# A change to a kernel

A Trainium2 kernel in raw Bass. Each change is traced through the code before it is run; then its result is given, and at the end why.

## The inputs

From the reference program:

~~~python
D_MODEL = 2048
BATCH = 1
SEQ = 256
DEPTH = 1
CHUNK = 64
D_MIX = D_MODEL
NORM_EPS = 1e-6
DSA_WIDTH = D_MIX // 2
DSA_HEAD_DIM = 128
DSA_HEADS = DSA_WIDTH // DSA_HEAD_DIM
IDX_HEADS = 16
IDX_DIM = 64
TOPK_MAX = 256
ROPE_THETA = 10000.0
RWKV_WIDTH = D_MIX - DSA_WIDTH
RWKV_HEAD_DIM = 64
RWKV_HEADS = RWKV_WIDTH // RWKV_HEAD_DIM
DECAY_LORA = 64
AICL_LORA = 64
GATE_LORA = 160
GN_EPS = 64e-5
N_GROUPS = 4
EXPERTS_PER_GROUP = 4
N_EXPERTS = N_GROUPS * EXPERTS_PER_GROUP
TOP_K_IN_GROUP = 2
D_EXPERT = 512
DSA_SPLITS = (DSA_WIDTH, DSA_WIDTH, DSA_WIDTH, IDX_HEADS * IDX_DIM, IDX_DIM, IDX_HEADS)
RWKV_SPLITS = (RWKV_WIDTH, DECAY_LORA, RWKV_WIDTH, RWKV_WIDTH, AICL_LORA, GATE_LORA)
DSA_COLS = sum(DSA_SPLITS)
RWKV_COLS = sum(RWKV_SPLITS)
IN_COLS = DSA_COLS + RWKV_COLS
DEPTH_2 = 2
HEAD_DIM = 128
EPS = 1e-6
DN_QK_HEADS = 8
DN_V_HEADS = 16
DN_DK = 128
DN_DV = 128
DN_CONV = 4
DN_CHUNK = 64
SW_HEADS = 8
SW_PATTERNS = ((128, 1), (512, 4), (2048, 16))
def setup_inputs(seed=0):
    out = dict(first_inputs(seed))
    for name, value in second_inputs(seed + 1).items():
        if name != "x":
            out[name + "_2"] = value
    return out
def setup_inputs(seed=0):
    import zlib
    import numpy as np
    out = dict(_drawn_inputs(seed))
    spreads = {}
    factors = {'q_gain': 4.986,
     'k_gain': 6.255,
     'k_k': 21.787,
     'ln_x_w': 12.994,
     'ln_x_b': 27.634,
     'b_route_group': 8.0,
     'b_route_expert': 23.059,
     'g_ffn': 4.313,
     'dn_norm_w_2': 23.272,
     'norm_w_2': 2.985}
    for name, (base, spread) in spreads.items():
        noise = np.random.default_rng([zlib.crc32(name.encode()), seed]).standard_normal(out[name].shape)
        drawn = base * np.exp(spread * noise) if base else spread * noise
        out[name] = __import__('jax').numpy.asarray(drawn.astype(out[name].dtype))
    for name, factor in factors.items():
        out[name] = (out[name] * factor).astype(out[name].dtype)
    return out
~~~

## The kernel

This version passes the check below. Parts that the changes do not touch are left out, as marked.

~~~python
import numpy as np
import concourse.bass as bass
from concourse import mybir
from concourse.alu_op_type import AluOpType as ALU
from contextlib import ExitStack
F32 = mybir.dt.float32
F32R = mybir.dt.float32r
ACT = mybir.ActivationFunctionType
AX = mybir.AxisListType.X
P = 128
S = 256
D = 2048
KT = D // P
NT = S // P
UNIT = 16
SUB = 8
RING = 3
NEXP, NGRP, EPG, DEXP = 16, 4, 4, 512
DSA_H, IDX_H, RWKV_P, DN_H, SW_H = 8, 16, 8, 8, 8
# ... lines 20 to 25 left out
U_PRO = 0
U_RW0 = U_PRO + 4 + IDX_H // 2
U_T1 = U_RW0 + 6
U_WOUT = U_T1 + 6 * RWKV_P - 6
U_MOE = U_WOUT + KT
U_AB = U_MOE + 12 * NEXP
# ... lines 32 to 35 left out
U_SOUT = U_SC + 96
# ... lines 37 to 42 stand in the diff
        mid = [("G", e + 1), ("D", e), ("U", e + 1)]
# ... lines 44 to 47 left out
DRAM_AT = {"G": 0, "U": 4, "D": 8}
# ... lines 49 to 60 left out
def _columns(parts):
    at, out = 0, {}
# ... lines 63 to 69 left out
def program(nc, stream, x_in, vecs_in, c0_in, c1_in, c2_in, lora_in, route_in, rbias_in, out):
    ctx = ExitStack()
    with ctx:
        def sb(name, shape, dt=F32):
            return ctx.enter_context(nc.sbuf_tensor(name, shape, dt))
        sems = {}
        def sem(name):
            if name not in sems:
                sems[name] = ctx.enter_context(nc.semaphore(name))
            return sems[name]
# ... lines 80 to 84 left out
        h_hi, h_lo = h_both[:, 0, :, :], h_both[:, 1, :, :]
        y_both = sb("y_both", [P, 2, 24, S], F32R)
        y_hi, y_lo = y_both[:, 0, :, :], y_both[:, 1, :, :]
# ... lines 88 to 96 left out
        gp = ctx.enter_context(nc.psum_tensor("gp", [P, 3, 512], F32))
        pm = ctx.enter_context(nc.psum_tensor("pm", [P, 5, 512], F32))
        def con(name):
            for table, t in ((C0, c0), (C1, c12), (C2, c12)):
                if name in table:
                    at, width = table[name]
# ... lines 103 to 108 left out
        def areas(start, parts):
            at, got = start, []
# ... lines 111 to 127 left out
        s_sub = sem("s_sub")
        s_evac = [sem(f"s_evac{k}") for k in range(3)]
        s_dv, s_ac = sem("s_dv_chain"), sem("s_ac_chain")
        s_zero = sem("s_zero")
        s_yhi, s_y = sem("s_yhi"), sem("s_y")
        def plus(ev, *more):
            return [a + b for a, b in zip(ev, more)]
# ... lines 135 to 149 stand in the diff
            with eng.Fori(0, n) as i:
                body(i)
        class Chain:
            def __init__(self, eng, s):
                self.eng, self.s, self.base, self.k, self.at = eng, s, 0, 0, None
            def link(self, ins):
                self.k += 1
                ins.then_inc(self.s, 1)
                self.eng.wait_ge(self.s, self.base + self.k if self.at is None else self.at + self.k)
            def loop(self, n, links, body):
                start = self.base + self.k
                with self.eng.Fori(0, n) as i:
                    self.at, self.k = start + links * i, 0
                    body(i)
                    assert self.k == links, self.k
                self.at, self.k, self.base = None, 0, start + links * n
            def turn(self, links, body, i):
                k = self.k
                body(i)
                assert self.k - k == links, self.k - k
# ... lines 170 to 178 left out
        (r_Y,), r_end = areas(r_end, [(4, P)])
# ... lines 180 to 184 left out
        r_Al = [r_al0, r_al1]
# ... lines 186 to 242 left out
        def _(sp):
# ... lines 244 to 247 left out
            def load(sub, src):
                sp.wait_ge(s_lo, sub - SLOTS + 1)
# ... lines 250 to 252 left out
                sp.dma_start(o, src).then_inc(s_stage[sub % SLOTS], 16)
            def loads(first, end):
                turns = (end - first) // SLOTS
                with sp.Fori(0, turns) as t:
                    for k in range(SLOTS):
                        sp.wait_ge(s_lo, SLOTS * t + (first - SLOTS + k + 1))
                        sp.dma_start(stage[:, (first + k) % SLOTS, :],
                                     half_of(RING * t + (first + k) // 2, (first + k) % 2)).then_inc(s_stage[(first + k) % SLOTS], 16)
                for sub in range(first + turns * SLOTS, end):
                    load(sub, half_of(sub // 2, sub % 2))
            for sub in range(SLOTS):
                sp.dma_start(stage[:, sub, :], half_of(sub // 2, sub % 2)).then_inc(s_stage[sub], 16)
            loads(SLOTS, 2 * U_MOE)
            group = [None] * NGRP
            for n, (kind, e) in enumerate(MOE):
# ... lines 268 to 271 left out
                at = group[j] + (U_MOE + 12 * (e % EPG) + DRAM_AT[kind])
# ... lines 273 to 291 left out
        def _(pool):
# ... lines 293 to 316 left out
            def rwkv(p, last=False):
                pool.wait_ge(sem("s_rw_A"), p + 1)
                level_masks(r_A, r_Al, p)
                if not last:
                    pool.dma_start(r_lora, lora_in[p + 1]).then_inc(sem("s_rw_lw"), 16)
# ... lines 322 to 346 left out
        def _(pe):
            T = nc.tensor
            def half(out_ap, sub, i, step, hi, lo, kts, first, last, tiles=(0, SUB)):
                slot = sub % RING
                if tiles[0] == 0:
                    pe.wait_ge(s_lo, sub + 1 + step * i)
                for t in range(*tiles):
                    w = slice(t * P, (t + 1) * P)
                    o, k = out_ap[t] if isinstance(out_ap, list) else out_ap, kts[t]
                    T.matmul(o, w_hi[:, slot, w], hi[:, k, :], start=first[t], stop=False)
                    T.matmul(o, w_hi[:, slot, w], lo[:, k, :], start=False, stop=False)
                    ins = T.matmul(o, w_lo[:, slot, w], hi[:, k, :], start=False, stop=last[t])
                if tiles[1] == SUB:
                    ins.then_inc(s_sub, 1)
            def unit(k, u, i, step, hi, lo):
                for hf_ in range(2):
                    half(gp[:, k, 0:S], 2 * u + hf_, i, 2 * step, hi, lo, [SUB * hf_ + t for t in range(SUB)],
                         [hf_ == 0 and t == 0 for t in range(SUB)], [hf_ == 1 and t == SUB - 1 for t in range(SUB)])
            def feed(n, i, u0, per, ev, tiles=(0, SUB)):
                j = n // 2
                k, first = j % 3, n % 2 == 0
                if first and tiles[0] == 0:
                    pe.wait_ge(s_evac[k], ev[k] + per // 3 * i + j // 3)
                half(gp[:, k, 0:S], 2 * u0 + n, i, 2 * per, h_hi, h_lo, [SUB * (n % 2) + t for t in range(SUB)],
                     [first and t == 0 for t in range(SUB)], [not first and t == SUB - 1 for t in range(SUB)], tiles)
            def norm_sum(n):
                pe.wait_ge(sem("s_acc"), ACC[n + 1])
                T.matmul(pm[:, 4, 0:S], ones[:, :], n_rs, start=True, stop=False)
                for k in range(SUMMED[n], KT):
                    pe.wait_ge(sem("s_sq"), KT * n + k + 1)
                    ins = T.matmul(pm[:, 4, 0:S], ones[:, :], hf[:, k, :], start=False, stop=k == KT - 1)
                ins.then_inc(sem("s_nsum"), 1)
            def first_unit(k, u, n):
                for hf_ in range(2):
                    pe.wait_ge(sem("s_hlo"), 4 * n + 2 * hf_ + 2)
# ... lines 382 to 441 left out
            for b in range(IDX_H // 2 + 6):
                u = 4 + b
                pe.wait_ge(s_evac[u % 3], u // 3)
                for hf_ in range(2):
                    half(gp[:, u % 3, 0:S], 2 * (U_PRO + u) + hf_, 0, 0, h_hi, h_lo, [SUB * hf_ + t for t in range(SUB)],
                         [hf_ == 0 and t == 0 for t in range(SUB)], [hf_ == 1 and t == SUB - 1 for t in range(SUB)])
# ... lines 448 to 455 stand in the diff
                if lv == 1:
# ... lines 457 to 478 left out
            def rwkv(p, last=False):
# ... lines 480 to 485 left out
# ... lines 486 to 497 stand in the diff
# ... lines 498 to 507 left out
                for hd in range(2):
# ... lines 509 to 512 left out
                    for c in range(NT):
                        cols = slice(c * P, (c + 1) * P)
                        T.matmul(pm[:, bank, c * P:(c + 1) * P], r_bt[rows, cols], r_rt[rows, cols], start=True, stop=True)
# ... lines 516 to 521 stand in the diff
                    if lv == 1:
                        pe.wait_ge(sem("s_rw_R"), 2 * p + 2)
                inverse(r_Al, r_X, r_Y, r_T, p, between, lambda lv: dsa(lv, p))
                pe.wait_ge(s_sy, 7 * p + 7)
                for c in range(NT):
# ... lines 527 to 535 left out
                    if c == 0:
                        pe.wait_ge(s_y, Y_T1 + 2 * p + 1)
# ... lines 538 to 559 left out
                transposes([(pm[:, 2, c * P:(c + 1) * P], r_X[:, c, :]) for c in range(NT)], sem("s_rw_yT"))
                feed1(11, p, last)
# ... lines 562 to 586 stand in the diff
                    pe.wait_ge(sem("s_hf"), 4 + kt // 4 + 1)
                ins = T.matmul(pm[0:20, 1, 0:S], route[:, kt, :], hf[:, kt, :], start=kt == 0, stop=kt == KT - 1)
            ins.then_inc(s_rt_pe, 1)
            htok_bank = [gp[:, 0, :], gp[:, 1, :], gp[:, 2, :], pm[:, 4, :], pm[:, 0, :], pm[:, 3, :], pm[:, 0, :], pm[:, 3, :]]
# ... lines 591 to 615 left out
            def down(u, banks):
                for hf_ in range(2):
                    sub = 2 * u + hf_
                    pe.wait_ge(s_lo, sub + 1)
# ... lines 620 to 626 left out
                    ins.then_inc(s_sub, 1)
            def packed(u, out_ap, src_hi, src_lo, k0, first, last):
                for hf_ in range(2):
                    sub = 2 * u + hf_
                    pe.wait_ge(s_lo, sub + 1)
# ... lines 632 to 637 left out
                    ins.then_inc(s_sub, 1)
# ... lines 639 to 686 left out
            def scatter_last(d):
                pe.wait_ge(sem("s_yg"), 9 + d)
                banks = ((gp[:, 0, :], gp[:, 1, :]), (gp[:, 2, :], pm[:, 4, :]), (pm[:, 0, :], pm[:, 1, :]),
# ... lines 690 to 692 left out
            def turned(e):
                pe.wait_ge(sem("s_me_up"), e + 1)
                pe.wait_ge(sem("s_me_he"), e)
                transposes([(gp[:, 1, k * P:(k + 1) * P], hef[:, k * P:(k + 1) * P]) for k in range(4)], sem("s_me_tr"))
# ... lines 697 to 862 left out
            def project(u0, ev, n, y_all):
                def turn(i, first=False):
                    for b in range(2):
                        pe.wait_ge(s_evac[b], ev[b] + i)
                        for s_ in range(3):
                            if first and b == 0 and s_ == 2:
                                pe.wait_ge(s_y, y_all)
                            half(gp[:, b, 0:S], 2 * u0 + 3 * b + s_, i, 6, y_hi, y_lo, [SUB * s_ + t for t in range(SUB)],
                                 [s_ == 0 and t == 0 for t in range(SUB)], [s_ == 2 and t == SUB - 1 for t in range(SUB)])
# ... lines 872 to 874 left out
            pe.wait_ge(s_y, Y_SC - 1)
# ... lines 876 to 885 left out
            pe.wait_ge(s_y, Y_SC + 16)
            project(U_SOUT, EV_SOUT, 4, Y_SC + 24)
        @block.scalar
        def _(act):
            A = nc.scalar
            chain = Chain(act, s_ac)
            def split(sub, i=0, step=0, end=N_SUBS):
                if isinstance(i, int) and sub + step * i >= end:
                    return
                slot, k = sub % RING, sub % SLOTS
                act.wait_ge(s_stage[k], 16 * (sub // SLOTS + 1) + 16 * (step // SLOTS) * i)
                if sub >= RING:
                    act.wait_ge(s_sub, sub - RING + 1 + step * i)
                A.activation(w_hi[:, slot, :], stage[:, k, :], ACT.Copy).then_inc(s_hi, 1)
            def ahead(u, i=0, step=0, end=N_SUBS):
                split(2 * u + RING, i, 2 * step, end)
                split(2 * u + RING + 1, i, 2 * step, end)
            def feed(n, i, u0, per):
                split(2 * u0 + n + 2, i, 2 * per)
            def done(u, i=0, step=0):
                act.wait_ge(s_sub, 2 * u + 2 + 2 * step * i)
# ... lines 907 to 910 left out
            def square(k, n=1):
                A.activation(hf[:, bass.ds(k, n), :], x[:, bass.ds(k, n), :], ACT.Square).then_inc(sem("s_sq"), n)
# ... lines 913 to 917 left out
            def norm(n, last=False):
# ... lines 919 to 921 left out
                for q in range(4):
                    act.wait_ge(sem("s_hf"), 4 * n + q + 1)
                    A.activation(h_hi[:, 4 * q:4 * q + 4, :], hf[:, 4 * q:4 * q + 4, :], ACT.Copy).then_inc(sem("s_hhi"), 1)
# ... lines 925 to 936 left out
            for j in range(4):
# ... lines 938 to 940 left out
                A.activation(o, gp[:, j % 3, 0:S], ACT.Copy).then_inc(s_evac[j % 3], 1)
# ... lines 942 to 954 left out
            for b in range(IDX_H // 2):
# ... lines 956 to 960 left out
                A.activation(qraw[:, b % 2, :], gp[:, u % 3, 0:S], ACT.Copy).then_inc(s_evac[u % 3], 1)
                if b:
                    relus(b - 1)
            def next1(j):
                return r_raw[:, j, 1:S + 1] if j < 3 else d_raw[:, j - 3, :]
            for j in range(6):
                if j < 5:
                    ahead(U_RW0 + j)
                else:
                    split(2 * (U_RW0 + j) + RING)
                done(U_RW0 + j)
                A.activation(next1(j), gp[:, j % 3, 0:S], ACT.Copy).then_inc(s_evac[j % 3], 1)
# ... lines 973 to 985 stand in the diff
                    for qt in range(NT):
                        A.activation(d_pr[:, qt, :], d_lg[:, qt, :], ACT.Exp, bias=d_nm[:, qt:qt + 1],
                                     accum_out=d_sum[:, qt:qt + 1]).then_inc(sem("s_ds_ex"), 1)
                if lv == 6:
                    act.wait_ge(sem("s_at_pT"), i + 1)
                    A.activation(d_pT.rearrange("p a b -> p (a b)"), pm[:, 3, :], ACT.Copy).then_inc(sem("s_at_pTo"), 1)
                    act.wait_ge(sem("s_at_o"), i + 1)
                    A.activation(y_hi[:, i, :], pm[:, 4, 0:S], ACT.Copy).then_inc(s_yhi, 1)
            def solver(Tt, it, between, after=None):
                for lv in range(1, 7):
                    act.wait_ge(s_t1, 7 * it + lv + 1)
                    A.activation(Tt.rearrange("p a b -> p (a b)"), pm[:, 0, :], ACT.Copy).then_inc(s_t1o, 1)
                    between(lv)
                    if after is not None:
# ... lines 1000 to 1009 stand in the diff
                chain.link(A.activation(r_a, pm[:, 1, 0:S], ACT.Exp, scale=-1.0, bias=vec("a0", p)))
                chain.link(A.activation(r_gates, r_gates, ACT.Ln, bias=1.0))
# ... lines 1012 to 1017 left out
                feed1(2, p, last)
# ... lines 1019 to 1023 left out
# ... lines 1024 to 1030 stand in the diff
                    act.wait_ge(sem("s_rw_mA"), 2 * p + hd + 1)
                    ins = A.activation(r_A[:, 2 * hd:2 * hd + 2, :].rearrange("p a b -> p (a b)"), pm[:, hd, 0:S], ACT.Copy)
                ins.then_inc(sem("s_rw_A"), 1)
# ... lines 1034 to 1042 stand in the diff
                    A.activation(r_U[:, c, :], pm[:, 4, c * P:(c + 1) * P], ACT.Copy).then_inc(sem("s_rw_U"), 1)
                    feed1(9 + c, p, last)
                act.wait_ge(sem("s_rw_my"), p + 1)
                A.activation(r_X[:, 0:2, :].rearrange("p a b -> p (a b)"), pm[:, 1, 0:S], ACT.Copy).then_inc(sem("s_rw_yt"), 1)
# ... lines 1047 to 1052 stand in the diff
                A.activation(r_tmp, pm[:, 4, 0:S], ACT.Ln, scale=1.0 / 64, bias=eps[:, 1:2]).then_inc(sem("s_ho_rv"), 1)
                act.wait_ge(sem("s_ho_rv"), p + 1)
# ... lines 1055 to 1077 stand in the diff
                A.activation(h_hi[:, 4 * q:4 * q + 4, :], hf[:, 4 * q:4 * q + 4, :], ACT.Copy).then_inc(sem("s_hhi"), 1)
            def token_rows(b):
                act.wait_ge(s_rt_pe, RT_PE[f"rows{b}"])
                bank = (gp[:, 0, :], gp[:, 1, :], gp[:, 2, :], pm[:, 4, :], pm[:, 0, :], pm[:, 3, :], pm[:, 0, :], pm[:, 3, :])[b]
# ... lines 1082 to 1111 left out
            for n, (kind, e) in enumerate(MOE):
                j = e // EPG - 1
                after = MOE[n - 1] if n else None
                for q in range(4):
                    ahead(U_MOE + 4 * n + q)
                    if kind == "G" and q == 3:
                        if e:
                            act.wait_ge(sem("s_me_up"), e)
                        if e < DENSE:
                            A.activation(sg, gp[:, 0:2, :].rearrange("p a b -> p (a b)"), ACT.Silu).then_inc(sem("s_me_sg"), 1)
                        else:
                            A.activation(sg[:, 0:512], gp[:, 0, :], ACT.Silu).then_inc(sem("s_me_sg"), 1)
# ... lines 1124 to 1134 left out
                    if (kind == "G" and q == 2 and e > DENSE) or (kind, e, q) == ("D", NEXP - 2, 2):
                        e_ = e - 1 if kind == "G" else NEXP - 1
                        act.wait_ge(sem("s_me_tr"), e_ - DENSE + 1)
                        A.activation(hes_hi[:, e_ % 2, :, :].rearrange("p b c -> p (b c)"), gp[:, 1, :], ACT.Copy).then_inc(sem("s_me_hhi"), 1)
# ... lines 1139 to 1155 left out
            A.activation(ab, gp[:, 0, 0:S], ACT.Copy).then_inc(s_evac[0], 1)
# ... lines 1157 to 1166 left out
            for j in range(6):
# ... lines 1168 to 1175 left out
                A.activation(o, gp[:, j % 3, 0:S], ACT.Copy).then_inc(s_evac[j % 3], 1)
            act.wait_ge(sem("s_ab_tokg"), 1)
            A.activation(egt, gtok[:, :, 0:16], ACT.Exp).then_inc(sem("s_ab_eg"), 1)
            def take2(j, i):
# ... lines 1180 to 1184 left out
                A.activation(o, gp[:, j % 3, 0:S], ACT.Copy).then_inc(s_evac[j % 3], 1)
# ... lines 1186 to 1190 left out
            def delta(i, last=False):
                act.wait_ge(s_y, Y_T2 + 2 * i)
# ... lines 1193 to 1268 left out
            def project(u0, ev):
                def turn(i):
                    for j in range(3):
                        ahead(u0 + j, i, 3)
                        if j:
                            act.wait_ge(s_evac[j - 1], ev[j - 1] + 1 + i)
                            square(2 * i + j - 1)
# ... lines 1276 to 1299 left out
        def _(dve):
            V = nc.vector
            chain = Chain(dve, s_dv)
            link = chain.link
            def split(sub, i=0, step=0, end=N_SUBS):
                if isinstance(i, int) and sub + step * i >= end:
                    return
                slot = sub % RING
                dve.wait_ge(s_hi, sub + 1 + step * i)
                V.tensor_tensor(w_lo[:, slot, :], stage[:, sub % SLOTS, :], w_hi[:, slot, :].bitcast(F32),
                                ALU.subtract).then_inc(s_lo, 1)
            def ahead(u, i=0, step=0, end=N_SUBS):
                split(2 * u + RING, i, 2 * step, end)
                split(2 * u + RING + 1, i, 2 * step, end)
            def feed(n, i, u0, per):
                split(2 * u0 + n + 2, i, 2 * per)
            def lower(lo, hi, full, s):
                V.tensor_tensor(lo, full, hi.bitcast(F32), ALU.subtract).then_inc(s, 1)
            def norm(n, gain, last=False):
# ... lines 1319 to 1324 left out
                def lowered(q):
                    dve.wait_ge(sem("s_hhi"), 4 * n + q + 1)
                    lower(h_lo[:, 4 * q:4 * q + 4, :], h_hi[:, 4 * q:4 * q + 4, :], hf[:, 4 * q:4 * q + 4, :], sem("s_hlo"))
# ... lines 1328 to 1407 left out
            for r in range(TOPK // 8):
                if r < 4:
                    ahead(U_RW0 + 1 + r)
                elif r == 4:
                    split(2 * (U_RW0 + 1 + r) + RING)
# ... lines 1413 to 1416 left out
            V.tensor_scalar(notsel, isc, MARK, BIG, ALU.not_equal, ALU.mult).then_inc(s_y, 1)
# ... lines 1418 to 1424 stand in the diff
                    V.tensor_tensor(d_t1, d_qn, bc(con("cos_q"), 2), ALU.mult)
                    link(V.tensor_tensor(d_t2, pm[:, 3, :].rearrange("p (a b) -> p a b", a=2), bc(con("sin_q"), 2), ALU.mult))
                    V.tensor_tensor(d_qk, d_t1, d_t2, ALU.add).then_inc(sem("s_at_qk"), 1)
                    dve.wait_ge(sem("s_at_vT"), i + 1)
                    V.tensor_copy(d_v.rearrange("p a b -> p (a b)"), pm[:, 4, 0:S]).then_inc(sem("s_at_v"), 1)
                if lv == 3:
                    dve.wait_ge(sem("s_ds_sc"), i + 1)
                    link(V.scalar_tensor_tensor(d_lg.rearrange("p a b -> p (a b)"), pm[:, 4, :], float(P ** -0.5),
                                                notsel.rearrange("p a b -> p (a b)"), ALU.mult, ALU.subtract))
                    V.reduce_max(d_nm, d_lg, AX, negate=True).then_inc(sem("s_at_nm"), 1)
                if lv == 5:
                    dve.wait_ge(sem("s_ds_ex"), NT * i + NT)
                    link(V.reciprocal(d_sum, d_sum))
                    for qt in range(NT):
                        ins = V.tensor_scalar(d_pr[:, qt, :], d_pr[:, qt, :], d_sum[:, qt:qt + 1], None, ALU.mult)
                    ins.then_inc(sem("s_at_pr"), 1)
                if lv == 6:
                    dve.wait_ge(s_yhi, Y_T1 + 2 * i)
                    lower(y_lo[:, i, :], y_hi[:, i, :], pm[:, 4, 0:S], s_y)
            def solver(Al, X, Y, it, between, after=None):
                dve.wait_ge(s_t1, 7 * it + 1)
                V.tensor_tensor(Y, pm[:, 0, :].rearrange("p (a b) -> p a b", a=4), bc(ident, 4), ALU.add).then_inc(s_sy, 1)
                V.tensor_tensor(X, Al[0], bc(ident, 4), ALU.add).then_inc(s_sx, 1)
                for lv in range(1, 7):
                    between(lv)
                    dve.wait_ge(s_sy, 7 * it + lv)
                    dve.wait_ge(s_dy, 6 * it + lv)
                    V.tensor_tensor(Y, Y, pm[:, 1, :].rearrange("p (a b) -> p a b", a=4), ALU.add).then_inc(s_sy, 1)
                    if lv < 6:
                        dve.wait_ge(s_sx, 6 * it + lv)
                        dve.wait_ge(s_dx, 5 * it + lv)
                        V.tensor_tensor(X, X, pm[:, 2, :].rearrange("p (a b) -> p a b", a=4), ALU.add).then_inc(s_sx, 1)
                    if after is not None:
# ... lines 1458 to 1464 stand in the diff
                                                 ALU.mult, ALU.add)
                link(ins)
                kk, kp, rk = r_D[:, 0, :], r_D[:, 1, :], r_D[:, 2, :]
                link(V.tensor_scalar(kk, r_mix[:, 1, :], vec("k_k", p), None, ALU.mult))
# ... lines 1469 to 1474 stand in the diff
                link(V.tensor_scalar(r_lw, r_lw, -float(np.exp(-0.5)), None, ALU.mult))
# ... lines 1476 to 1483 left out
                                          ALU.add)
# ... lines 1485 to 1496 stand in the diff
                V.tensor_tensor(r_bt, r_tmp, r_Pi, ALU.mult)
                V.tensor_tensor(r_kt, kp, r_Pi, ALU.mult)
# ... lines 1499 to 1504 stand in the diff
                                          bc(con("strict"), 2), ALU.mult)
# ... lines 1506 to 1511 left out
                dve.wait_ge(sem("s_qk_rs"), p + 1)
# ... lines 1513 to 1519 stand in the diff
                    rows = slice(64 * hd, 64 * hd + 64)
                    ins = V.tensor_scalar(r_S[rows, rows], pm[rows, 0, rows], r_sc[rows, :], None, ALU.mult)
                ins.then_inc(sem("s_rw_S"), 1)
                feed1(9, p, last)
                feed1(10, p, last)
                y_, yc = r_X[:, 2:4, :].rearrange("p a b -> p (a b)"), r_Y[:, 0:2, :].rearrange("p a b -> p (a b)")
                dve.wait_ge(sem("s_rw_yTo"), p + 1)
# ... lines 1527 to 1532 stand in the diff
                link(V.scalar_tensor_tensor(r_sq, r_sq, vec("lnb", p), rk, ALU.add, ALU.add))
# ... lines 1534 to 1552 stand in the diff
            V.memset(w16e, -1.0)
# ... lines 1554 to 1556 left out
            for kt in range(KT):
# ... lines 1558 to 1561 left out
            def lowered(q):
                dve.wait_ge(sem("s_hhi"), 4 + q + 1)
                lower(h_lo[:, 4 * q:4 * q + 4, :], h_hi[:, 4 * q:4 * q + 4, :], hf[:, 4 * q:4 * q + 4, :], sem("s_hlo"))
# ... lines 1565 to 1637 left out
            def scattered(n, kt, bank):
                dve.wait_ge(sem("s_sct"), n + 1)
                xs = x[:, kt:kt + 2, :].rearrange("p a b -> p (a b)")
                V.tensor_tensor(xs, xs, bank, ALU.add).then_inc(sem("s_xs"), 1)
            last_bank = (gp[:, 0, :], gp[:, 1, :], gp[:, 2, :], pm[:, 4, :], pm[:, 0, :], pm[:, 1, :], pm[:, 2, :], pm[:, 3, :])
            for n, (kind, e) in enumerate(MOE):
                j = e // EPG - 1
                after = MOE[n - 1] if n else None
                for q in range(4):
                    ahead(U_MOE + 4 * n + q)
                    if kind == "U" and q == 3:
# ... lines 1649 to 1651 left out
                        dve.wait_ge(s_sub, 2 * (U_MOE + 4 * n + 3) + 2)
# ... lines 1653 to 1676 left out
                    if kind == "D" and e < DENSE:
                        xs = x[:, 4 * q:4 * q + 4, :]
# ... lines 1679 to 1818 left out
            def swa(i, last=False):
# ... lines 1820 to 1848 left out
                dve.wait_ge(sem("s_at_o"), DSA_H + i + 1)
                V.tensor_tensor(w_yf, w_z, pm[:, 0, 0:S], ALU.mult).then_inc(sem("s_yf"), 1)
                dve.wait_ge(s_yhi, Y_T2 + 2 * i + 1)
# ... lines 1852 to 1860 left out
            def project(u0):
                def turn(i):
                    for s_ in range(6):
                        split(2 * u0 + RING + s_, i, 6)
                        if s_ % 3 == 2:
                            b = s_ // 3
                            dve.wait_ge(s_sub, 2 * u0 + s_ + 1 + 6 * i)
                            V.tensor_tensor(x[:, 2 * i + b, :], x[:, 2 * i + b, :], gp[:, b, 0:S], ALU.add).then_inc(s_evac[b], 1)
# ... lines 1869 to 1872 left out
            def shortconv(i):
                for n in range(12):
                    bb, j, k = n // 4, n % 4, n % 3
                    ahead(U_SC + n, i, 12)
                    if j == 2:
                        kc = (n - 1) % 3
                        dve.wait_ge(s_evac[kc], EV_SC[kc] + (n - 1) // 3 + 1 + 4 * i)
                        dve.wait_ge(s_sub, 2 * (U_SC + n) + 2 + 24 * i)
                        V.tensor_tensor(q_cu[:, bb, 2:S + 2], q_c[:, bb, :], gp[:, k, 0:S], ALU.mult).then_inc(s_evac[k], 1)
# ... lines 1882 to 1928 left out
        return np.concatenate([np.asarray(values[n], np.float32) for n, _ in order], 1)
    return pack(c0, _C0), pack(c1, _C1), pack(c2, _C2)
def _blocks(w):
    k, n = w.shape
    return w.reshape(k // P, P, n // P, P).transpose(2, 1, 0, 3)
# ... lines 1934 to 1936 left out
def _stream(a):
    out = np.empty((N_UNITS, P, UNIT * P), np.float32)
    w = a["w_in"][0]
    q, k, v, qi, ki, wi = np.split(w[:, :4176], np.cumsum([1024, 1024, 1024, 1024, 64]), 1)
    r, dw, kr, vr, da, dg = np.split(w[:, 4176:], np.cumsum([1024, 64, 1024, 1024, 64]), 1)
    def put(u, blocks, step=1):
# ... lines 1943 to 1951 stand in the diff
            out[u + 4 * j:u + 4 * j + 4] = m[0, e].reshape(KT, P, DEXP).transpose(1, 0, 2).reshape(4, P, UNIT * P)
        out[u + 8:u + 12] = a["w_e_down"][0, e].reshape(4, P, D).transpose(1, 0, 2).reshape(4, P, UNIT * P)
    w = a["hyb_w_in_2"][0]
    aq, ak, av, az, ab, aa, bq, bk, bv, bz = np.split(
        w, np.cumsum([1024, 1024, 2048, 2048, 16, 16, 3072, 1024, 1024]), 1)
    gap = np.zeros((D, 16), np.float32)
    put(U_AB, _blocks(_wide(aa, gap, ab)))
    bav, baz, bbq = _blocks(av), _blocks(az), _blocks(bq)
    for j, b in enumerate((_blocks(aq), _blocks(ak), bav[0::2], bav[1::2], baz[0::2], baz[1::2])):
# ... lines 1961 to 1990 left out
    return np.ascontiguousarray(np.concatenate([got[n] for n, _ in _VEC], 1))
# ... lines 1992 to 2018 left out
~~~

## The check

Each version is built for the chip and then run in the instruction-level simulator with its race detector on. The run must end, and the outputs must be finite and agree with the reference within bounds. A version can fail by a data race, a semaphore race, a deadlock, NaN or inf, wrong values, a read of memory that it has not written, or a refusal by the build. The simulator fills memory that was never written with NaN and refuses most reads of bytes that still belong to an earlier tile.

## Change 1, to the kernel above

~~~diff
--- before.py
+++ after.py
@@ -37,6 +37,17 @@
 N_UNITS = U_SOUT + 24
 N_SUBS = 2 * N_UNITS
 SLOTS = 2 * RING
+def _consumed(first, template, turns, per_turn, last_feed, folds):
+    at, sub = {}, first
+    for i in range(turns + 1):
+        for kind, n in template:
+            if (kind == "F" and i < turns and not (i == turns - 1 and n >= last_feed)) or (kind == "W" and i):
+                at[i, kind, n] = sub
+                sub += 1
+    assert sub == first + turns * per_turn - (per_turn - last_feed) + turns * folds
+    return at
+T1_AT = _consumed(2 * U_T1, [("F", 0), ("F", 1), ("W", 0), ("F", 2), ("F", 3), ("W", 1), ("F", 4), ("W", 2)] +
+                  [("F", n) for n in range(5, 12)] + [("W", 3)], RWKV_P, 12, 0, 4)
 def _moe_order():
     stages = [("G", 0), ("U", 0)]
     for e in range(NEXP - 1):
@@ -135,15 +146,14 @@
         EV_PRO = [0, 0, 0]
         EV_RW0 = plus(EV_PRO, 4, 4, 4)
         EV_T1 = plus(EV_RW0, 2, 2, 2)
-        EV_WOUT = plus(EV_T1, *[2 * RWKV_P - 2] * 3)
-        EV_AB = plus(EV_WOUT, 6, 5, 5)
+        EV_AB = plus(EV_T1, 6 * RWKV_P - 6, 4 * RWKV_P, 0)
         EV_DN0 = plus(EV_AB, 1, 0, 0)
         EV_T2 = plus(EV_DN0, 2, 2, 2)
         EV_HOUT = plus(EV_T2, *[4 * DN_H - 2] * 3)
         EV_SC = plus(EV_HOUT, 8, 8, 0)
         EV_SOUT = plus(EV_SC, 32, 32, 32)
         Y_T1, Y_T2, Y_SC = 1, 17, 33
-        SUMMED = [8, 15, 12, 15, 15]
+        SUMMED = [8, 12, 12, 15, 15]
         ACC = [sum(SUMMED[:n]) - n for n in range(6)]
         LOADS = 4
         def loop(eng, n, body):
@@ -448,8 +458,22 @@
                     if 1 <= b <= IDX_H // 2:
                         (rotation, scores)[hf_](b - 1)
             def feed1(n, i, last, tiles=(0, SUB)):
-                if not last:
-                    feed(n, i, U_T1, 6, EV_T1, tiles)
+                if last:
+                    return
+                first = n % 2 == 0
+                if first and tiles[0] == 0:
+                    pe.wait_ge(s_evac[0], EV_T1[0] + 6 * i + n // 2)
+                half(gp[:, 0, 0:S], T1_AT[i, "F", n], 0, 0, h_hi, h_lo, [SUB * (n % 2) + t for t in range(SUB)],
+                     [first and t == 0 for t in range(SUB)], [not first and t == SUB - 1 for t in range(SUB)], tiles)
+            def fold1(i, w, banks):
+                half([banks[t // 4][:, t // 2 % 2 * S:(t // 2 % 2 + 1) * S] for t in range(SUB)], T1_AT[i, "W", w], 0, 0, y_hi, y_lo,
+                     [(i - 1, DSA_H + i - 1)[t % 2] for t in range(SUB)], [t % 2 == 0 for t in range(SUB)],
+                     [t % 2 == 1 for t in range(SUB)])
+            def fold1_turn(i, w):
+                if i:
+                    pe.wait_ge(s_evac[1], EV_T1[1] + 4 * (i - 1) + w)
+                    pe.wait_ge(s_evac[2], EV_T1[2])
+                    fold1(i, w, (gp[:, 1, :], gp[:, 2, :]))
             def feed1_quarter(q, i, last):
                 feed1(5 + q // 2, i, last, ((0, SUB // 2), (SUB // 2, SUB))[q % 2])
             def dsa(lv, i):
@@ -486,12 +510,14 @@
                 feed1(0, p, last)
                 feed1(1, p, last)
                 pe.wait_ge(s_y, Y_T1 + 2 * p)
+                fold1_turn(p, 0)
                 pe.wait_ge(sem("s_rw_kk2"), p + 1)
                 T.matmul(pm[:, 3, 0:S], con("heads"), r_sq, start=True, stop=True).then_inc(sem("s_rw_kkn"), 1)
                 feed1(2, p, last)
                 pe.wait_ge(sem("s_qk_sq"), p + 1)
                 T.matmul(pm[:, 4, :], ones[:, :], d_sq, start=True, stop=True).then_inc(sem("s_qk_ss"), 1)
                 feed1(3, p, last)
+                fold1_turn(p, 1)
                 feed1(4, p, last)
                 pe.wait_ge(sem("s_rw_ops"), p + 1)
                 transposes([(pm[:, 3, 0:P], r_mix[:, 2, 0:P]), (pm[:, 3, P:2 * P], r_mix[:, 2, P:S]),
@@ -516,6 +542,7 @@
                         ins = T.matmul(pm[:, bank, (2 + c) * P:(3 + c) * P], r_kt[rows, cols], r_rt[rows, cols], start=True,
                                        stop=True)
                     ins.then_inc(sem("s_rw_mR"), 1)
+                fold1_turn(p, 2)
                 pe.wait_ge(sem("s_rw_R"), 2 * p + 1)
                 def between(lv):
                     feed1_quarter(lv - 1, p, last)
@@ -562,25 +589,18 @@
                 pe.wait_ge(sem("s_rw_yTo"), p + 1)
                 T.matmul(pm[:, 3, 0:S], con("heads"), r_X[:, 2:4, :].rearrange("p a b -> p (a b)"), start=True, stop=True)
                 T.matmul(pm[:, 3, S:2 * S], con("heads"), r_D[:, 2, :], start=True, stop=True).then_inc(sem("s_rw_mean"), 1)
+                fold1_turn(p, 3)
                 pe.wait_ge(sem("s_rw_yc2"), p + 1)
                 T.matmul(pm[:, 4, 0:S], con("heads"), r_Y[:, 2:4, :].rearrange("p a b -> p (a b)"), start=True,
                          stop=True).then_inc(sem("s_rw_var"), 1)
             pe.wait_ge(sem("s_lora_in"), 4)
-            loop(pe, RWKV_P - 1, rwkv)
-            rwkv(RWKV_P - 1, True)
-            pe.wait_ge(s_y, Y_T2 - 1)
-            def wout(i, first=False):
-                for j in range(3):
-                    pe.wait_ge(s_evac[j], EV_WOUT[j] + i)
-                    for hf_ in range(2):
-                        if first and j == 0 and hf_:
-                            pe.wait_ge(s_y, Y_T2)
-                        half(gp[:, j, 0:S], 2 * (U_WOUT + j) + hf_, i, 6, y_hi, y_lo, [SUB * hf_ + t for t in range(SUB)],
-                             [hf_ == 0 and t == 0 for t in range(SUB)], [hf_ == 1 and t == SUB - 1 for t in range(SUB)])
-            wout(0, True)
-            loop(pe, 4, lambda i: wout(i + 1))
-            pe.wait_ge(s_evac[0], EV_WOUT[0] + 5)
-            unit(0, U_WOUT + 15, 0, 0, y_hi, y_lo)
+            for p in range(RWKV_P):
+                rwkv(p, p == RWKV_P - 1)
+            pe.wait_ge(s_y, Y_T2)
+            for w in range(4):
+                pe.wait_ge(s_evac[1], EV_T1[1] + 4 * (RWKV_P - 1) + (w if w == 3 else 0))
+                fold1(RWKV_P, w, ((gp[:, 1, :], gp[:, 2, :]), (pm[:, 0, :], pm[:, 1, :]), (pm[:, 2, :], pm[:, 3, :]),
+                                  (gp[:, 1, :], gp[:, 2, :]))[w])
             norm_sum(1)
             for kt in range(KT):
                 if kt % 4 == 0:
@@ -973,13 +993,18 @@
                 if j == 0:
                     relus(IDX_H // 2 - 1)
             def take1(j, i):
-                done(U_T1 + j, i, 6)
+                act.wait_ge(s_sub, T1_AT[i, "F", 2 * j + 1] + 1)
                 A.activation(next1(j), gp[:, j % 3, 0:S], ACT.Copy).then_inc(s_evac[j % 3], 1)
             def feed1(n, i, last):
                 if not last:
-                    feed(n, i, U_T1, 6)
-                    if n % 2 == 0 and n:
+                    if n == 6 or (i == 0 and n in (2, 4)):
                         take1(n // 2 - 1, i)
+                    split(T1_AT[i, "F", n] + 2)
+            def fold1(i, w, last=False):
+                if i:
+                    if w < 2 and not last:
+                        take1(w, i)
+                    split(T1_AT[i, "W", w] + 2, 0, 0, 2 * U_MOE)
             def dsa(lv, i):
                 if lv == 4:
                     act.wait_ge(sem("s_at_nm"), i + 1)
@@ -1000,10 +1025,11 @@
                         after(lv)
             def rwkv(p, last=False):
                 for k in range(3):
-                    act.wait_ge(s_evac[k], EV_RW0[k] + 2 + 2 * p)
+                    act.wait_ge(s_evac[k], EV_T1[k] + (6 * p if k == 0 else 0))
                 A.activation(d_sq, d_raw[:, 0:2, :].rearrange("p a b -> p (a b)"), ACT.Square).then_inc(sem("s_qk_sq"), 1)
                 feed1(0, p, last)
                 feed1(1, p, last)
+                fold1(p, 0, last)
                 act.wait_ge(s_y, Y_T1 + 2 * p)
                 act.wait_ge(sem("s_lora_in"), 5 + p)
                 A.activation(r_lw, pm[:, 0, 0:S], ACT.Exp, scale=-1.0, bias=vec("w0", p))
@@ -1024,7 +1050,9 @@
                 act.wait_ge(sem("s_qk_ss"), p + 1)
                 A.activation(d_rs, pm[:, 4, :], ACT.Ln, scale=1.0 / P, bias=eps[:, 0:1]).then_inc(sem("s_qk_rv"), 1)
                 feed1(3, p, last)
+                fold1(p, 1, last)
                 feed1(4, p, last)
+                fold1(p, 2, last)
                 act.wait_ge(sem("s_rw_tT"), p + 1)
                 A.activation(r_tok.rearrange("p a b -> p (a b)"), pm[:, 3, :], ACT.Copy).then_inc(sem("s_rw_tok"), 1)
                 for hd in range(2):
@@ -1034,9 +1062,13 @@
                 act.wait_ge(sem("s_qk_rv"), p + 1)
                 A.activation(d_rs, d_rs, ACT.Exp, scale=-0.5).then_inc(sem("s_qk_rs"), 1)
                 solver(r_T, p, lambda lv: feed1(5 + lv // 2, p, last) if lv % 2 else None, lambda lv: dsa(lv, p))
+                if not last:
+                    take1(3, p)
                 for c in range(NT):
                     act.wait_ge(sem("s_rw_mrhs"), NT * p + c + 1)
                     A.activation(r_rhs[:, c, :], pm[:, 3, c * P:(c + 1) * P], ACT.Copy).then_inc(sem("s_rw_rhs"), 1)
+                    if c and not last:
+                        take1(4, p)
                     if c == 0:
                         feed1(8, p, last)
                     act.wait_ge(sem("s_rw_mU"), NT * p + c + 1)
@@ -1047,6 +1079,9 @@
                 act.wait_ge(sem("s_rw_yT"), p + 1)
                 A.activation(r_X[:, 2:4, :].rearrange("p a b -> p (a b)"), pm[:, 2, 0:S], ACT.Copy).then_inc(sem("s_rw_yTo"), 1)
                 feed1(11, p, last)
+                if not last:
+                    take1(5, p)
+                fold1(p, 3, last)
                 act.wait_ge(sem("s_rw_yc"), p + 1)
                 A.activation(r_Y[:, 2:4, :], r_Y[:, 0:2, :], ACT.Square).then_inc(sem("s_rw_yc2"), 1)
                 act.wait_ge(sem("s_rw_var"), p + 1)
@@ -1055,23 +1090,15 @@
                 A.activation(r_tmp, r_tmp, ACT.Exp, scale=-0.5).then_inc(sem("s_ho_rs"), 1)
                 act.wait_ge(sem("s_yf"), p + 1)
                 A.activation(y_hi[:, p + DSA_H, :], r_sq, ACT.Copy).then_inc(s_yhi, 1)
-                if not last:
-                    take1(5, p)
             act.wait_ge(s_zero, 6)
             act.wait_ge(sem("s_eps"), 2)
             A.preload_act_table_set(LN_EXP)
-            chain.loop(RWKV_P - 1, 2, rwkv)
-            chain.turn(2, lambda i: rwkv(i, True), RWKV_P - 1)
-            split(2 * U_WOUT + 2)
-            def wout(i, end=N_SUBS):
-                for j in range(3):
-                    ahead(U_WOUT + j, i, 3, end)
-                    act.wait_ge(s_evac[j], EV_WOUT[j] + 1 + i)
-                    square(3 * i + j)
-            loop(act, 4, wout)
-            wout(4, 2 * U_MOE)
-            act.wait_ge(s_evac[0], EV_AB[0])
-            square(15)
+            for p in range(RWKV_P):
+                chain.turn(2, lambda i: rwkv(i, i == RWKV_P - 1), p)
+            for w in range(4):
+                fold1(RWKV_P, w, True)
+                act.wait_ge(s_evac[1], EV_T1[1] + 4 * (RWKV_P - 1) + w + 1)
+                square(4 * w, 4)
             inverse_root(1)
             def high(q):
                 act.wait_ge(sem("s_hf"), 4 + q + 1)
@@ -1418,7 +1445,15 @@
             dve.wait_ge(s_y, Y_T1)
             def feed1(n, i, last):
                 if not last:
-                    feed(n, i, U_T1, 6)
+                    split(T1_AT[i, "F", n] + 2)
+            def fold1(i, w):
+                if i:
+                    split(T1_AT[i, "W", w] + 2, 0, 0, 2 * U_MOE)
+            def folded1(i, w, banks):
+                if i:
+                    dve.wait_ge(s_sub, T1_AT[i, "W", w] + 1)
+                    xs = x[:, 4 * w:4 * w + 4, :]
+                    V.tensor_tensor(xs, xs, banks.rearrange("p a (b c) -> p (a b) c", b=2), ALU.add).then_inc(s_evac[1], 1)
             def dsa(lv, i):
                 if lv == 1:
                     dve.wait_ge(sem("s_at_rot"), i + 1)
@@ -1458,7 +1493,7 @@
                         after(lv)
             def rwkv(p, last=False):
                 for j in range(3):
-                    dve.wait_ge(s_evac[j], EV_RW0[j] + 1 + 2 * p)
+                    dve.wait_ge(s_evac[j], EV_T1[j] + (6 * p - 3 if j == 0 and p else 0))
                 link(V.tensor_tensor(r_D, r_raw[:, :, 0:S], r_raw[:, :, 1:S + 1], ALU.subtract))
                 for j in range(3):
                     ins = V.scalar_tensor_tensor(r_mix[:, j, :], r_D[:, j, :], vec("mu", p + 8 * j), r_raw[:, j, 1:S + 1],
@@ -1469,6 +1504,7 @@
                 V.tensor_tensor(r_sq, kk, kk, ALU.mult).then_inc(sem("s_rw_kk2"), 1)
                 feed1(0, p, last)
                 feed1(1, p, last)
+                fold1(p, 0)
                 dve.wait_ge(sem("s_rw_kkn"), p + 1)
                 V.tensor_scalar(r_tmp, pm[:, 3, 0:S], 1e-24, None, ALU.max).then_inc(sem("s_rw_kkm"), 1)
                 dve.wait_ge(sem("s_rw_sig"), p + 1)
@@ -1485,12 +1521,14 @@
                 link(ins)
                 V.tensor_tensor(r_lw, r_cum, r_lw, ALU.subtract).then_inc(sem("s_rw_cc"), 1)
                 feed1(2, p, last)
+                folded1(p, 0, gp[:, 1:3, :])
                 link(V.tensor_scalar(kp, r_a, -1.0, vec("k_a", p), ALU.add, ALU.mult))
                 link(V.scalar_tensor_tensor(kp, kp, 1.0, r_mix[:, 1, :], ALU.add, ALU.mult))
                 V.scalar_tensor_tensor(rk, r_mix[:, 0, :], vec("r_k", p), kp, ALU.mult, ALU.mult)
                 dve.wait_ge(sem("s_rw_nrm"), 2 * p + 2)
                 link(V.tensor_tensor(kk, kk, r_tmp, ALU.mult))
                 feed1(3, p, last)
+                fold1(p, 1)
                 dve.wait_ge(sem("s_rw_exp"), p + 1)
                 V.scalar_tensor_tensor(r_at, kk, -1.0, r_lw, ALU.mult, ALU.mult)
                 link(V.tensor_tensor(r_tmp, kk, r_a, ALU.mult))
@@ -1499,6 +1537,8 @@
                 V.tensor_tensor(r_sc, r_P[:, P - 1:P], r_em[:, 1:2], ALU.mult)
                 V.tensor_tensor(r_rt, r_mix[:, 0, :], r_P, ALU.mult).then_inc(sem("s_rw_ops"), 1)
                 feed1(4, p, last)
+                folded1(p, 1, gp[:, 1:3, :])
+                fold1(p, 2)
                 dve.wait_ge(sem("s_rw_A"), p + 1)
                 for hd in range(2):
                     ins = V.tensor_tensor(r_Aak[:, 2 * hd:2 * hd + 2, :], pm[:, hd, S:2 * S].rearrange("p (a b) -> p a b", a=2),
@@ -1513,7 +1553,12 @@
                 V.scalar_tensor_tensor(d_qn[:, 0, :], d_raw[:, 0, :], vec("q_gain"), d_rs[:, 0:S], ALU.mult, ALU.mult)
                 V.scalar_tensor_tensor(d_qn[:, 1, :], d_raw[:, 1, :], vec("k_gain"), d_rs[:, S:2 * S], ALU.mult,
                                        ALU.mult).then_inc(sem("s_ds_qn"), 1)
-                solver(r_Al, r_X, r_Y, p, lambda lv: feed1(5 + lv // 2, p, last) if lv % 2 else None, lambda lv: dsa(lv, p))
+                def between(lv):
+                    if lv % 2:
+                        feed1(5 + lv // 2, p, last)
+                    if lv == 2:
+                        folded1(p, 2, gp[:, 1:3, :])
+                solver(r_Al, r_X, r_Y, p, between, lambda lv: dsa(lv, p))
                 feed1(8, p, last)
                 dve.wait_ge(sem("s_rw_mS"), p + 1)
                 for hd in range(2):
@@ -1527,6 +1572,7 @@
                 dve.wait_ge(sem("s_rw_mean"), p + 1)
                 V.scalar_tensor_tensor(yc, pm[:, 3, 0:S], -1.0 / 64, y_, ALU.mult, ALU.add).then_inc(sem("s_rw_yc"), 1)
                 feed1(11, p, last)
+                fold1(p, 3)
                 V.tensor_tensor(rk, pm[:, 3, S:2 * S], r_mix[:, 2, :], ALU.mult)
                 dve.wait_ge(sem("s_ho_rs"), p + 1)
                 link(V.scalar_tensor_tensor(r_sq, yc, vec("lnw", p), r_tmp, ALU.mult, ALU.mult))
@@ -1534,19 +1580,13 @@
                 V.tensor_tensor(r_sq, r_sq, r_g, ALU.mult).then_inc(sem("s_yf"), 1)
                 dve.wait_ge(s_yhi, Y_T1 + 2 * p + 1)
                 lower(y_lo[:, p + DSA_H, :], y_hi[:, p + DSA_H, :], r_sq, s_y)
+                folded1(p, 3, gp[:, 1:3, :])
             dve.wait_ge(s_zero, 6)
-            chain.loop(RWKV_P - 1, 16, rwkv)
-            chain.turn(16, lambda i: rwkv(i, True), RWKV_P - 1)
-            split(2 * U_WOUT + 2)
-            def wout(i, end=N_SUBS):
-                for j in range(3):
-                    ahead(U_WOUT + j, i, 3, end)
-                    dve.wait_ge(s_sub, 2 * (U_WOUT + j) + 2 + 6 * i)
-                    V.tensor_tensor(x[:, 3 * i + j, :], x[:, 3 * i + j, :], gp[:, j, 0:S], ALU.add).then_inc(s_evac[j], 1)
-            loop(dve, 4, wout)
-            wout(4, 2 * U_MOE)
-            dve.wait_ge(s_sub, 2 * (U_WOUT + 15) + 2)
-            V.tensor_tensor(x[:, 15, :], x[:, 15, :], gp[:, 0, 0:S], ALU.add).then_inc(s_evac[0], 1)
+            for p in range(RWKV_P):
+                chain.turn(16, lambda i: rwkv(i, i == RWKV_P - 1), p)
+            for w in range(4):
+                fold1(RWKV_P, w)
+                folded1(RWKV_P, w, (gp[:, 1:3, :], pm[:, 0:2, :], pm[:, 2:4, :], gp[:, 1:3, :])[w])
             link(V.tensor_tensor_scan(iota, ones[:, :], ones[:, :], 0.0, ALU.mult, ALU.add))
             V.tensor_scalar(iota48, iota[:, 0:4], -1.0, float(12 * EPG), ALU.add, ALU.mult)
             V.memset(w16, NEG)
@@ -1943,9 +1983,18 @@
         n = blocks.shape[0]
         out[u:u + step * (n - 1) + 1:step] = blocks.reshape(n, P, UNIT * P)
     put(U_PRO, _blocks(np.concatenate([_wide(ki, ki), _wide(dg[:, 128:], wi), _wide(dw, da), dg[:, :128], qi], 1)))
+    def put_half(sub, tiles):
+        out[sub // 2, :, sub % 2 * SUB * P:(sub % 2 + 1) * SUB * P] = np.stack(tiles, 1).reshape(P, SUB * P)
+    wo = a["w_out"][0].reshape(KT, P, KT, P)
     for j, m in enumerate((r, kr, vr, q, k, v)):
-        put(U_RW0 + j, _blocks(m), 6)
-    put(U_WOUT, _blocks(a["w_out"][0]))
+        b = _blocks(m)
+        put(U_RW0 + j, b[:1])
+        for i in range(RWKV_P - 1):
+            for n in range(2):
+                put_half(T1_AT[i, "F", 2 * j + n], [b[i + 1, :, SUB * n + t] for t in range(SUB)])
+    for i in range(1, RWKV_P + 1):
+        for n in range(4):
+            put_half(T1_AT[i, "W", n], [wo[(i - 1, DSA_H + i - 1)[t % 2], :, 4 * n + t // 2] for t in range(SUB)])
     for e in range(NEXP):
         u = U_MOE + 12 * e
         for j, m in enumerate((a["w_e_gate"], a["w_e_up"])):
~~~

### Trace

1. Hunks in order.
- `_consumed`/`T1_AT`: a table of half-unit positions for feeds "F" and folds "W".
- `EV_*`: `EV_WOUT` goes, and `EV_AB` becomes `EV_T1` plus (42, 32, 0). `SUMMED[1]` goes from 15 to 12.
- PE `feed1`: always writes `gp[:, 0, 0:S]` and waits on `s_evac[0]`. `fold1` and `fold1_turn` write `gp` banks 1 and 2 from `y_hi`/`y_lo`.
- PE `rwkv`: four `fold1_turn` calls. The tail has the loop unrolled, `wout` removed, and four folds into `gp`/`pm` bank pairs.
- ACT `take1`/`feed1`/`fold1`: new waits and new places for `take1`. The first waits of `rwkv` use `EV_T1`, and the tail squares four tiles at a time.
- DVE `feed1`/`fold1`/`folded1`: splits, and `x` adds that increment `s_evac[1]`. The first waits of `rwkv` and the tail change too.
- `_stream`: `put_half` stores the halves in `T1_AT` order.

2. Positions. Turns 0 to 6 have 12 F each (84), and turns 1 to 8 have 4 W each (32), 116 in all. The assert has 8\*12 - 12 + 8\*4 = 116, so it holds. The old layout had U_T1 plus 42 units plus 16 units, or 116 halves up to `U_MOE`, so the stream length agrees. In turn 0, F0 to F11 lie at first+0 to first+11. Turn 1 has F0 at +12, F1 at +13, W0 at +14, F2 at +15.

3. Splits. RW0 ends with `split(2 * (U_RW0 + j) + RING)` at j=5, which is 2\*U_T1 + 1. `split(T1_AT[0,"F",0] + 2)` then takes first+2, the next one. ACT and DVE both go F0, F1, W0, (F2), F3, W1, F4, W2, then F5, F6, F7 at levels 1, 3, 5, then F8 to F11, W3. That is the template's order. In turn 8, W0+2 and W1+2 are split, while W2+2 equals 2\*U_MOE and is skipped by `end`. The old `wout(4, 2 * U_MOE)` stopped at the same half, so this closes.

4. Stream contents. A fold tile t takes rows `(i-1, DSA_H+i-1)[t%2]` and output tile 4n + t//2. PE uses the same k list and writes `banks[t // 4]`, half `t // 2 % 2`. For t=5 this is output tile 4n+2, second bank, first half. DVE adds `"p a (b c) -> p (a b) c"` to `x[:, 4w:4w+4]`, which gives the same tile. Values agree.

5. Does a second `start` in one bank spoil the first group? The pair t=0,1 finishes before t=2 starts. The Trainium skill's PSUM page says `first_mm` clears bits over the bank and not data, so the finished tile stays.

6. Is `y` ready for the fold? In turn p, PE waits `s_y` for `Y_T1 + 2 * p` before `fold1_turn(p, 0)`. Each earlier turn adds two increments (DSA level 6 and the RWKV `lower`), so 1 + 2p covers tiles p-1 and 8+p-1. `lower` itself follows `s_yhi`, so the high part is there too.

7. Feed banks. PE now writes every feed to bank 0: `half(gp[:, 0, 0:S], T1_AT[i, "F", n], ...)`. It reuses the bank after `pe.wait_ge(s_evac[0], EV_T1[0] + 6 * i + n // 2)`. The consumer is ACT's `take1`. Only its wait line changed; the next line stays `A.activation(next1(j), gp[:, j % 3, 0:S], ACT.Copy).then_inc(s_evac[j % 3], 1)`. Do the two sides agree for j = 1, 2, 4, 5? They do not. ACT reads bank 1 or 2 and increments `s_evac[1]` or `s_evac[2]`, while PE left the data in bank 0 and counts `s_evac[0]`.

8. Counts. `EV_PRO` is 0, the 12 prologue and indexer units give 4 per bank, and RW0's six give 2 more, so `EV_T1` = (6, 6, 6). Turn 0 runs as follows.
- F0: PE waits `s_evac[0]` >= 6, met. F0 and F1 run.
- ACT runs `take1(0, 0)` in `feed1(2)`. It waits for F1, reads bank 0, and `s_evac[0]` becomes 7.
- F2: PE waits for 7, met. F2 and F3 run into bank 0.
- ACT runs `take1(1, 0)` in `feed1(4)`. It waits for F3, reads stale `gp[:, 1]`, and `s_evac[1]` becomes 7.
- F4: PE waits `s_evac[0]` >= 6 + 0 + 2 = 8, but the value is 7.

9. Can anything else raise `s_evac[0]` to 8? `folded1` does nothing at i=0, and increments only `s_evac[1]` anyway. `take1(2)` would raise bank 2's semaphore. `take1(3)` has j % 3 == 0, but it waits for `T1_AT[0, "F", 7] + 1`, a half that PE issues after F4. PE is blocked at F4 and therefore never sends the transposes behind `s_rw_tT`. ACT, after `feed1(4)`, waits on `s_rw_tT`. DVE waits on `s_rw_A`, which ACT sends after that. SP runs dry on `s_lo`. The cycle is closed. The new `EV_AB`, with 42 for bank 0 and 0 for bank 2, confirms that all six takes of a turn are counted on `s_evac[0]`.

10. Could a race or wrong read be reported before the block? The stale read of bank 1 follows RW0's last write there, ordered by RW0's `done(U_RW0 + 4)` on ACT. No fold writes bank 1 in turn 0. `next1(1)` overwrites `r_raw[:, 1]` after F3. F3 lies behind PE's `s_rw_kk2` wait, and DVE increments that after the mixing that reads `r_raw`. The ACT and DVE waits at `rwkv` entry want `s_evac[1]` >= 6, met by RW0. ACT's own wait precedes its increment in program order. DVE's precedes `s_rw_kk2` and hence F3. No two increments compete for one wait. The stale bytes are finite and reach no output before the stop.

11. Remaining places. `SUMMED[1]` = 12 pairs with `square(4 * w, 4)`, whose `then_inc` adds n, so `s_sq` still gains 16. The left-out accumulation lines cannot be checked. Tail folds 1 and 2 use `pm` banks 0 to 3 after `s_y` >= `Y_T2`, the last `lower`, which follows the evacuation of those banks. The new DVE add takes one PSUM operand plus one SBUF operand, which is legal.

12. Weighing. The mismatch of steps 7 to 9 is certain on every schedule and is met in turn 0 at F4. The wrong-bank reads would also give wrong values, but the run cannot reach an output. The forecast is a deadlock.

Verdict before the run: it deadlocks (chance of passing: 3 in 100).

### Result

The version deadlocked.

~~~text
DeadlockException: Deadlock detected!
simulate(): machine quiescent with 21 timeline(s) still parked — deadlock:
  core 0 I-17246: parked on SemWait { wait: SyncWait { sync_type: semaphore, id: 156, ant_name: Some("s_rw_tT"), wait_mode: sem_ge_imm, wait_value: Some(1), wait_reg: None }, receive_overhead_ns: 8 }
  core 0 I-20739: parked on SemWait { wait: SyncWait { sync_type: semaphore, id: 140, ant_name: Some("s_rw_A"), wait_mode: sem_ge_imm, wait_value: Some(1), wait_reg: None }, receive_overhead_ns: 7 }
[cut]
~~~

## Trying a fix

Steps 7 to 9 found the fault: the first parked wait is `s_rw_tT` for 1, which step 9 places on ACT; the other is `s_rw_A` for 1, which it places on DVE. The list is cut, so PE's wait at F4 is not shown. The repair makes `take1` read bank 0 and count `s_evac[0]`. It also returns take 0 to `feed1(2)`, because in later turns F1 does not order it after DVE's reads of `r_raw`.

~~~diff
--- before.py
+++ after.py
@@ -995,13 +995,13 @@
             def take1(j, i):
                 act.wait_ge(s_sub, T1_AT[i, "F", 2 * j + 1] + 1)
-                A.activation(next1(j), gp[:, j % 3, 0:S], ACT.Copy).then_inc(s_evac[j % 3], 1)
+                A.activation(next1(j), gp[:, 0, 0:S], ACT.Copy).then_inc(s_evac[0], 1)
             def feed1(n, i, last):
                 if not last:
-                    if n == 6 or (i == 0 and n in (2, 4)):
+                    if n in (2, 6) or (i == 0 and n == 4):
                         take1(n // 2 - 1, i)
                     split(T1_AT[i, "F", n] + 2)
             def fold1(i, w, last=False):
                 if i:
-                    if w < 2 and not last:
+                    if w == 1 and not last:
                         take1(w, i)
                     split(T1_AT[i, "W", w] + 2, 0, 0, 2 * U_MOE)
~~~

Each feed pair is now copied from bank 0 and raises `s_evac[0]`, so F4 sees 8. Seven turns of six takes add 42, as `EV_AB` expects, while bank 1 gains only the 32 folds. Take 0 keeps its turn-0 place in every turn, before PE's wait at F2, so no new cycle appears. The remaining risk is a race or a count in left-out lines, such as the accumulation behind `SUMMED`. A pass is likely. Chance of passing: 82 in 100.

The patched version passed the check.

The run confirms that bank 0 with `s_evac[0]` cures the deadlock; the patched version was not run on a chip. Moving take 0 gives up its earlier place in turns 1 to 6, perhaps more order than needed. No run tested it alone. That F1 "does not order it after DVE's reads" was a guess about left-out lines 480 to 485. What orders the new place is not printed either: it may stand in those lines or in lines 1012 to 1017. The messages name no engine, and Pool's printed `pool.wait_ge(sem("s_rw_A"), p + 1)` asks for the same count as DVE's, so the parked `s_rw_A` wait may be Pool's or DVE's; either fits the cause.

## Why change 1 failed

The code's own rule decides it: where a bank's writer waits on a semaphore for its release, the bank must be released on that semaphore. Before the change both sides used `j % 3`: PE's `feed` picked the bank and its `s_evac[k]` by it, and `take1` read and released the same bank.

By the code's semaphore arithmetic a chip would hang too, since nothing else can raise `s_evac[0]` before F4. The Trainium skill's page on debugging hangs lists unsatisfiable waits as a cause. Not run on a chip.

The trace in hindsight. The forecast was right. Steps 7 to 9 decided it, and they hold.

Step 10 tested only `next1(1)`, behind F3, and only for turn 0. It left out `next1(0)`: in turns 1 to 6, the change runs `take1(0)` in `fold1`, after a wait for F1 alone. PE issues F1 before its `s_rw_kk2` wait, and both halves of the feed were split in the previous turn. No printed line orders this write after DVE's reads of `r_raw[:, 0]`; left-out lines 480 to 485 might. The failing run stopped in turn 0 and never came to it. The patched version moves the take back to `feed1(2)`, so its pass does not show whether the earlier place races.

Step 11 left open the accumulation code that pairs with `SUMMED`, which is not printed (the `ACC` formula itself is). The patched version leaves it unchanged and passes.

To carry over. When a change moves a producer to one PSUM bank, check that each consumer reads that bank and raises the semaphore the producer waits on, counting the first turn by hand. When a copy-out is also moved earlier, check every destination slice against its last readers, the first slice included.
